# A change to a kernel

A Trainium2 kernel in raw Bass. Each change is traced through the code before it is run; then its result is given, and at the end why.

## The inputs

From the reference program:

~~~python
D_MODEL = 1024
BATCH = 1
SEQ = 512
DEPTH = 1
N_MEM = 256
Q_BLOCK = 128
RMS_EPS = 1e-6
NEG_INF = -1e30
ROPE_THETA = 10000.0
POS_OFFSET_MAX = 1024
DIFF_HEADS = 8
DIFF_HALF_DIM = 32
DIFF_V_DIM = 2 * DIFF_HALF_DIM
DIFF_QK_WIDTH = DIFF_HEADS * 2 * DIFF_HALF_DIM
DIFF_WIDTH = DIFF_HEADS * DIFF_V_DIM
MLA_HEADS = 8
MLA_Q_RANK = 256
MLA_KV_RANK = 128
MLA_NOPE_DIM = 64
MLA_ROPE_DIM = 32
MLA_QK_DIM = MLA_NOPE_DIM + MLA_ROPE_DIM
MLA_V_DIM = 64
MLA_WIDTH = MLA_HEADS * MLA_V_DIM
MIX_WIDTH = DIFF_WIDTH + MLA_WIDTH
IN_SPLITS = (DIFF_QK_WIDTH,
             2 * DIFF_QK_WIDTH,
             2 * DIFF_QK_WIDTH + DIFF_WIDTH,
             2 * DIFF_QK_WIDTH + DIFF_WIDTH + MLA_Q_RANK,
             2 * DIFF_QK_WIDTH + DIFF_WIDTH + MLA_Q_RANK + MLA_KV_RANK)
IN_PROJ_WIDTH = IN_SPLITS[-1] + MLA_ROPE_DIM
MEM_HEADS = 4
MEM_HEAD_DIM = 128
MEM_WIDTH = MEM_HEADS * MEM_HEAD_DIM
N_GROUPS = 4
EXPERTS_PER_GROUP = 8
N_EXPERTS = N_GROUPS * EXPERTS_PER_GROUP
def setup_inputs(seed=0):
    out = dict(first_inputs(seed))
    for name, value in second_inputs(seed + 1).items():
        if name != "x":
            out[name + "_2"] = value
    return out
def setup_inputs(seed=0):
    import zlib
    import numpy as np
    out = dict(_drawn_inputs(seed))
    spreads = {}
    factors = {'diff_lambda_q2': 3.245,
     'diff_lambda_k2': 7.009,
     'norm_cross_g': 8.0,
     'norm_mem_g': 5.101,
     'b_group_router': 5.846,
     'b_expert_router': 3.158,
     'ln_mix_2': 3.029,
     'ln_ffn_2': 2.937,
     'ln_mem_2': 8.0,
     'gdn_norm_2': 5.245,
     'swa_sinks_2': 35.524,
     'ln_kv_2': 8.0}
    for name, (base, spread) in spreads.items():
        noise = np.random.default_rng([zlib.crc32(name.encode()), seed]).standard_normal(out[name].shape)
        drawn = base * np.exp(spread * noise) if base else spread * noise
        out[name] = jnp.asarray(drawn.astype(out[name].dtype))
    for name, factor in factors.items():
        out[name] = (out[name] * factor).astype(out[name].dtype)
    return out
~~~

## The kernel

This version passes the check below. Parts that the changes do not touch are left out, as marked.

~~~python
import math
from collections import defaultdict
from contextlib import ExitStack
import concourse.bass as bass
import numpy as np
from concourse import mybir
F32 = mybir.dt.float32
F32R = mybir.dt.float32r
I32 = mybir.dt.int32
U32 = mybir.dt.uint32
ALU = mybir.AluOpType
ACT = mybir.ActivationFunctionType
AX_X = mybir.AxisListType.X
P = 128
S = 512
# ... lines 16 to 38 left out
GDN_HEADS, GDN_D = 6, 128
# ... lines 40 to 49 left out
CONST = {}
# ... lines 51 to 54 left out
    CONST[_n] = (_w, _k)
# ... lines 56 to 95 left out
        self.sems, self.count, self.seen, self.waited = {}, {}, {}, {}
# ... lines 97 to 100 left out
    def done(self, ins, name, label=None, by=1):
        ins.then_inc(self.sem(name), by)
        self.count[name] = self.count.get(name, 0) + by
        if label is not None:
            self.seen[name, label] = self.count[name]
# ... lines 106 to 109 left out
    def need(self, eng, name, label):
        self.wait(eng, name, self.plan[name, label])
    def step(self, eng, ins, name, label=None):
        self.done(ins, name, label)
        self.wait(eng, name, self.count[name])
def program(nc, a, plan):
    with ExitStack() as ctx:
        ev = Events(nc, ctx, plan)
        done, need, step = ev.done, ev.need, ev.step
        at = [16512]
# ... lines 120 to 136 left out
        SCI, _ = place("scratch_as_int", [P, 2, S], I32, sc_at)
        G, g_at = place("g", [P, 24, S], F32)
        GR, _ = place("g_as_split", [P, 24, S], F32R, g_at)
        GI, _ = place("g_as_int", [P, 24, S], I32, g_at)
        CB, _ = place("consts", [P, CONST_W], F32)
        VB, _ = place("vectors", [P, VEC_W], F32)
        ROOTS, _ = place("roots", [P, 64], F32)
        LB, _ = place("lists", [P, LISTS_W], F32)
        COL, col_at = place("columns", [P, 96], F32)
        COLI, _ = place("columns_as_int", [P, 96], I32, col_at)
        COLU, _ = place("columns_as_uint", [P, 96], U32, col_at)
        pairs = [ctx.enter_context(nc.psum_tensor(f"ps_pair{i}", [P, 2, 512], F32)) for i in range(2)]
        ps_t = [ctx.enter_context(nc.psum_tensor(f"ps_turn{i}", [P, 512], F32)) for i in range(2)]
        ps_o, ps_m = (ctx.enter_context(nc.psum_tensor(n, [P, 512], F32)) for n in ("ps_out", "ps_shared"))
        ps_lin, ps_s = ([q[:, i, :] for i in range(2)] for q in pairs)
        def const(name, rows=P):
            o, w = CONST[name]
            return CB[0:rows, o:o + w]
        def col(i, rows=slice(0, P)):
# ... lines 156 to 160 left out
        ident = const("ident")
# ... lines 162 to 201 left out
            def tensor(self, pe):
                for j in range(self.nt):
                    self.tensor_tile(pe, j)
                    for stage in self.beside.get(j, ()):
                        stage.tensor(pe)
            def early(self, j, n0, n1):
                def tensor(pe):
                    self.tensor_steps(pe, j, n0, n1)
                    self.begun[j] = n1
# ... lines 211 to 278 left out
            def tensor(self, pe):
                pass
            def scalar(self, act):
                split_high(act, self.t)
            def vector(self, dve):
                split_low(dve, self.t)
# ... lines 285 to 311 left out
                def scalar(act):
                    self.wait_tile(act, k)
                    done(act.activation(self.sq_tile(k), self.src(k), ACT.Square), "norm_act", (self.name, "sq", k))
                def vector(dve):
                    need(dve, "norm_act", (self.name, "sq", k))
                    if k:
                        step(dve, dve.tensor_tensor(self.sq_tile(0), self.sq_tile(0), self.sq_tile(k), ALU.add),
                             "norm_dve", (self.name, "sum"))
# ... lines 320 to 364 left out
            def scalar(self, act):
                if not self.roots_of:
                    self.scalar_squares(act)
                    self.scalar_root(act)
                self.scalar_high(act)
# ... lines 370 to 397 left out
            def vector(self, dve):
                if not self.roots_of:
                    self.vector_squares(dve)
                    self.vector_root(dve)
                self.vector_out(dve)
# ... lines 403 to 427 left out
            def tensor(self, pe):
                if not self.roots_of:
                    self.tensor_sum(pe)
                self.tensor_spread(pe)
# ... lines 432 to 445 left out
            def tensor(self, pe):
                pass
            def scalar(self, act):
                self.waits(act)
                for k in range(self.kt):
                    done(act.activation(self.high(k), self.src(k), ACT.Copy), "split_act", (self.name, k))
# ... lines 452 to 458 left out
                def scalar(act):
                    self.wait_each(act, k)
                    done(act.activation(self.high(k), self.src(k), ACT.Copy), "split_act", (self.name, k))
                def vector(dve):
                    self.wait_each(dve, k)
                    need(dve, "split_act", (self.name, k))
                    done(dve.tensor_tensor(self.low(k), self.src(k), self.high(k).bitcast(F32), ALU.subtract),
                         "split_dve", (self.name, k))
# ... lines 467 to 473 left out
            def tensor(self, pe):
                pass
            def scalar(self, act):
                for k in range(self.kt):
                    self.wait_src(act, k)
                    self.higher(act, k)
            def vector(self, dve):
                for k in range(self.kt):
                    self.lower(dve, k)
# ... lines 483 to 497 left out
            def scalar(self, act):
                for k in range(KT):
                    self.wait_src(act, k)
                    self.higher(act, k)
                    self.norm.square(act, k)
            def vector(self, dve):
                for k in range(KT):
                    self.lower(dve, k)
                    self.norm.add_square(dve, k)
# ... lines 507 to 516 left out
                def vector(dve):
                    self.lower(dve, KT - 1)
                    self.norm.add_square(dve, KT - 1)
# ... lines 520 to 543 left out
        class On:
            def __init__(self, tensor=None, scalar=None, vector=None, gpsimd=None, sync=None):
                nothing = lambda eng: None
                self.tensor, self.scalar, self.vector = tensor or nothing, scalar or nothing, vector or nothing
                self.gpsimd, self.sync = gpsimd or nothing, sync or nothing
# ... lines 549 to 576 left out
            def vector(self, dve):
                pass
# ... lines 579 to 645 left out
                def vector(dve):
                    if here(n - 1):
                        self.dve_probs(dve, n - 1)
                    if here(n):
                        self.dve_max(dve, n)
                return On(tensor=tensor, scalar=scalar, vector=vector)
            def scored(self, n):
                def tensor(pe):
                    if n == 0:
                        self.wait_scores(pe)
                    self.pe_scores(pe, n)
# ... lines 657 to 845 left out
        class HeadNorm:
            def __init__(self, name, tiles, src, parts, scale, finish, wait_src, scratch, wait_tile=None, banks=None):
# ... lines 848 to 877 left out
                def scalar(act):
                    need(act, "hn_pe", (self.name, "sum", self.tiles - 1))
                    done(act.activation(self.root, ps_m[0:self.rows, :], ACT.Sqrt, bias=col(C_EPS, slice(0, self.rows)),
                                        scale=self.scale), "hn_act", (self.name, "root"))
                def vector(dve):
                    need(dve, "hn_act", (self.name, "root"))
                    step(dve, dve.reciprocal(self.root, self.root), "hn_dve", (self.name, "rstd"))
# ... lines 885 to 899 left out
                def vector(dve):
                    need(dve, "hn_pe", (self.name, "spread", k))
                    self.finish(dve, k, self.bank(k)[:, :], (self.name, k))
# ... lines 903 to 949 left out
            def tensor(self, pe):
                pass
            def vector(self, dve):
                for part in range(2):
                    self.part(part).vector(dve)
# ... lines 955 to 997 left out
            def scalar(self, act):
                for part in range(2):
                    self.part_scalar(act, part)
        ropes = {"n": 0}
        class Rope:
            def __init__(self, name, tiles, rows, perm, cos, sin, waits):
# ... lines 1004 to 1016 left out
            def scalar(self, act):
                pass
# ... lines 1019 to 1036 left out
                def tensor(pe):
                    self.waits(pe, k)
                    claim(pe)
                    done(pe.matmul(ps_m[r, :], self.perm[r, r], x, start=True, stop=True), "rope_pe", (self.name, k))
                    held.append(("rope_dve", (self.name, "swap", k)))
# ... lines 1042 to 1094 left out
        n_ckv.total, n_ckv.at = H[:, 6, :], 4
# ... lines 1096 to 1098 left out
        def causal_pv(v, heads_per_tile=2):
            def pv(h):
                rows = slice(64 * (h % 2), 64 * (h % 2) + 64)
# ... lines 1102 to 1111 left out
        diff.banks = pairs[1:]
# ... lines 1113 to 1176 left out
            def scalar(act):
                turn.scalar(act)
                need(act, "rope_dve", ("mla_q", 0))
                done(act.copy(keys_at[h][64:96], ROPED[64:96]), "mla_act", "keys")
# ... lines 1181 to 1208 left out
        mla = Attention("mla", MLA_HEADS, "causal", MLA_QK ** -0.5,
# ... lines 1210 to 1214 left out
                        wait_out=lambda e: need(e, "att_pe", ("values", diff.h0 + DIFF_HEADS - 1)),
# ... lines 1216 to 1267 left out
                def vector(dve):
                    need(dve, "hn_pe", ("diff", "spread", k))
                    diff_gain(dve, k, ps_m[:, :], ("diff", k))
# ... lines 1271 to 1476 left out
        def router_vector(dve):
            st = lambda ins, label=None: step(dve, ins, "route_dve", label)
            ts, tt = dve.tensor_scalar, dve.tensor_tensor
            wide = lambda f, n: f.to_broadcast([P, QT, n])
# ... lines 1481 to 1582 left out
        rows = slice(0, SLOTS)
# ... lines 1584 to 1612 left out
        for kind, b in macros:
# ... lines 1614 to 1727 left out
        def mem2_take(act, i):
# ... lines 1729 to 1734 left out
            act.copy(dest, ps_lin[i % 2][:, 0:NMEM]).then_inc(mem2_taken, 1)
# ... lines 1736 to 1746 left out
        def mem2_turn_take(act, l):
            act.wait_ge(mem2_done, MEM2_DONE.index(("turn", l)) + 1)
            act.copy(G[:, 22 + l, :], ps_s[0]).then_inc(mem2_taken, 1)
# ... lines 1750 to 1853 left out
        def moe_scalar(act):
            act.sem_inc(e_taken, 1)
            act.sem_inc(e_free, 1)
            for kind, b in macros:
                if kind == "gate":
                    act.wait_ge(piece_done, served[b, 1])
                    act.activation(SG[b % 2], ps_gu[b % 2][rows, 0:256], ACT.Silu).then_inc(m_silu, 1)
                elif kind == "turn":
                    act.wait_ge(h_turned, b + 1)
                    act.copy(HT[:, b % 2, :], ps_gu[b % 2][:, 256:384]).then_inc(h_taken, 1)
                elif kind == "down":
# ... lines 1865 to 1869 left out
                    act.copy(YB[:, b % 2, :], ps_y[b % 2][:, :]).then_inc(y_taken, 1)
# ... lines 1871 to 1874 left out
                else:
                    extras = n_extra(act)
                    act.wait_ge(y_stored[0], 16 * (X_AT // 2))
                    with act.Fori(0, extras) as j:
                        act.wait_ge(extra_free, 3 * j + 5)
                        act.activation(SG[0], ps_gu[0][rows, 0:256], ACT.Silu).then_inc(e_silu, 1)
                        act.wait_ge(e_h_turned, j + 1)
                        act.copy(HT[:, 0, :], ps_gu[0][:, 256:384]).then_inc(e_h_taken, 1)
                        act.wait_ge(extra_free, 3 * j + 6)
                        act.wait_ge(e_free, j + 1)
                        act.copy(YB[:, 0, :], ps_y[0][:, :]).then_inc(e_taken, 1)
# ... lines 1886 to 1970 left out
                step(pool, pool.tensor_tensor(X[:, k, :], X[:, k, :], R_FINAL1, ALU.mult), "final1_pool")
# ... lines 1972 to 1978 left out
        fl.append(On(tensor=moe_tensor, scalar=moe_scalar, vector=moe_vector, gpsimd=moe_gpsimd))
# ... lines 1980 to 1986 left out
        GC, KDEC, GLAST, NGAM, GAM, SSK, MM, MKG, RINV, EQ, SSO = (tab(176 + 24 * n) for n in range(11))
# ... lines 1988 to 2063 left out
        def roots_tensor(pe):
            need(pe, "comb_dve", "roots")
            for n, bank, at_ in (("mix0", ps_m, 4), ("final1", ps_s[0], 0)):
                for i in range(QT):
                    last = pe.matmul(bank[:, i * P:(i + 1) * P], ROOTS[:, at_ + i:at_ + i + 1].to_broadcast([P, P]),
                                     ident, start=True, stop=True)
# ... lines 2070 to 2077 left out
        fl.append(On(tensor=combine_tensor, scalar=combine_scalar, vector=combine_vector))
# ... lines 2079 to 2091 left out
        INCT = G[:, 18, 0:P]
        halves = ((0, 3), (3, 6))
        pair = lambda bank: bank[:, 0:3 * P].rearrange("p (h c) -> p h c", c=P)
# ... lines 2095 to 2100 stand in the diff
        as_ch = lambda f: f.rearrange("p (c h) -> p c h", h=GDN_HEADS)
        is_conv = lambda j: FIRST_K <= j < FIRST_Z
        def gdn_act(act, j, t, out):
# ... lines 2104 to 2126 left out
                                                       in1=acc, op0=ALU.mult, op1=ALU.add), "conv_dve", j)
            return On(vector=vector)
        def gates_vector(dve):
# ... lines 2130 to 2135 stand in the diff
            st(tt(as_ch(BETA), BA[:, :, 0:GDN_HEADS], r12, ALU.mult), "b")
            st(tt(as_ch(GATE), BA[:, :, GDN_HEADS:2 * GDN_HEADS], r12, ALU.mult))
            st(tt(as_ch(GATE), as_ch(GATE), DT_ROW.unsqueeze(1).to_broadcast([P, QT, GDN_HEADS]), ALU.add))
# ... lines 2139 to 2185 left out
        att_mem0.banks = pairs[1:]
        LOW, HIGH, HALF = flat(AF, 0, 15), flat(AF, 24, 8), flat(H, 0, 6)
        LT, TT, UU, CM = ([six_of(HIGH, n), six_of(LOW, n), six_of(HIGH, n)] for n in range(4))
        RR = [six_of(HIGH, 4), six_of(LOW, 4), six_of(LOW, 7)]
        INT = [six_of(HALF, 2), six_of(HALF, 3), six_of(LOW, 8)]
        KG = [six_of(HALF, 0), six_of(LOW, 5), six_of(LOW, 9)]
# ... lines 2192 to 2197 stand in the diff
        tokens = lambda c: slice(c * P, (c + 1) * P)
        qT, kT, vT = ((lambda h, c, n=n: G[:, n + h, tokens(c)]) for n in (0, GDN_HEADS, 2 * GDN_HEADS))
        chain_banks = [ps_t, ps_s, ps_t, ps_t]
        state_banks = (ps_o, ps_m)
        first_last = lambda q: range(*halves[q])
        end_of = {0: None, 2: 0, 3: 2}
        def three(pe, bank, q, lhs, rhs, label):
# ... lines 2205 to 2210 stand in the diff
            done(last, "c_pe", label)
        def three_scaled(dve, q, out, in0, scalar, in1, op0, op1, label):
            for n, h in enumerate(first_last(q)):
                done(dve.scalar_tensor_tensor(out=out(h), in0=in0(n, h), scalar=scalar(h), in1=in1(n, h), op0=op0,
                                              op1=op1), "c_dve", label)
        def decay(c, banks, free):
            def tensor(pe):
                need(pe, "gate_dve", "incl")
                for q in range(2):
                    need(pe, *free(q))
                    three(pe, banks[q], q, lambda h: col_of(GATE, c, h).to_broadcast([P, P]), lambda h: INCT, ("e", c, q))
# ... lines 2222 to 2232 left out
            def scalar(act):
                for q in range(2):
                    need(act, "c_dve", ("e", c, q))
                    h0, h1 = halves[q]
                    done(act.activation(INT[c][:, h0:h1, :], INT[c][:, h0:h1, :], ACT.Exp), "c_act", ("e", c, q))
# ... lines 2238 to 2242 left out
        def query_norm(h, bank, free):
            return square_norm("q", h, lambda c: qT(h, c), FIRST_Q + h, EQ, bank, free)
# ... lines 2245 to 2275 left out
            step(dve, dve.tensor_scalar(EQ, EQ, EPS, GDN_D * EPS, ALU.add, ALU.mult), "c_dve", "eq")
        def products(c, free):
            banks = chain_banks[c]
            def tensor(pe):
                for q in range(2):
                    need(pe, *free(q))
                    if q == 0 and c == 0:
                        need(pe, "conv_act", FIRST_K + GDN_HEADS - 1)
                    three(pe, banks[q], q, lambda h: kT(h, c), lambda h: kT(h, c), ("kk", c, q))
            def vector(dve):
# ... lines 2286 to 2292 stand in the diff
                for q in range(2):
                    need(dve, "c_pe", ("kk", c, q))
                    need(dve, "c_act", ("e", c, q))
                    three_scaled(dve, q, lambda h: LT[c][:, h, :], lambda n, h: pair(banks[q])[:, n, :],
# ... lines 2297 to 2361 stand in the diff
                for q in range(2):
                    need(pe, *free(q))
                    if c == 0:
# ... lines 2365 to 2374 left out
        def rows_in(c, name, banks, free):
            src, dest, scale, made = {"KG": (kT, KG[c], MKG, ("c_dve", "mkg")),
# ... lines 2377 to 2383 left out
            def vector(dve):
# ... lines 2385 to 2392 left out
                for q in range(2):
                    need(dve, "c_pe", (name, c, q))
                    h0, h1 = halves[q]
                    done(dve.tensor_tensor(dest[:, h0:h1, :], pair(banks[q]), by_cols(scale, c, q), ALU.mult), "c_dve",
                         (name, c, q))
            return On(tensor=tensor, vector=vector)
        def from_state(c):
            def tensor(pe):
                for q in range(2):
                    need(pe, *(("c_act", ("S", 0, q)) if c == 1 else ("c_dve", ("S", c - 1, q))))
                    three(pe, state_banks[q], q, lambda h: kT(h, c), lambda h: ST[:, h, :], ("kS", c, q))
            def vector(dve):
                for q in range(2):
                    need(dve, "c_pe", ("kS", c, q))
                    need(dve, "c_dve", ("VR", c, q))
                    three_scaled(dve, q, lambda h: VR[c][:, h, :], lambda n, h: pair(state_banks[q])[:, n, :],
                                 lambda h: col_of(NGAM, c, h), lambda n, h: VR[c][:, h, :], ALU.mult, ALU.add,
                                 ("rhs", c, q))
            return On(tensor=tensor, vector=vector)
# ... lines 2412 to 2417 stand in the diff
                        need(pe, "norm_act", ("q", "square", GDN_HEADS - 1))
                    three(pe, state_banks[q], q, lambda h: RR[c][:, h, :], lambda h: VR[c][:, h, :], ("x", c, q))
            def scalar(act):
                for q in range(2):
                    h0, h1 = halves[q]
                    need(act, "c_pe", ("x", c, q))
                    done(act.copy(VR[c][:, h0:h1, :], pair(state_banks[q])), "c_act", ("x", c, q))
            return On(tensor=tensor, scalar=scalar)
        def next_state(c):
            def tensor(pe):
                for q in range(2):
                    need(pe, "c_act", ("x", c, q))
                    need(pe, "c_dve", ("KG", c, q))
                    three(pe, state_banks[q], q, lambda h: KG[c][:, h, :], lambda h: VR[c][:, h, :], ("kv", c, q))
            def scalar(act):
                for q in range(2):
                    if c == 0:
                        h0, h1 = halves[q]
# ... lines 2436 to 2448 left out
        def read_state(c, free):
            def tensor(pe):
                for q in range(2):
                    need(pe, *free(q))
                    need(pe, *(("c_act", ("S", 0, q)) if c == 1 else ("c_dve", ("S", c - 1, q))))
                    three(pe, out_banks[q][0], q, lambda h: qT(h, c), lambda h: ST[:, h, :], ("qS", c, q))
# ... lines 2455 to 2461 left out
        def outputs(c, free):
            def bank(q):
# ... lines 2464 to 2470 left out
            def vector(dve):
                for q in range(2):
                    if c:
                        need(dve, "c_pe", ("in", c, q))
                        need(dve, "c_act", ("qS", c, q))
                        h0, h1 = halves[q]
                        done(dve.tensor_tensor(INT[c][:, h0:h1, :], G[:, h0:h1, tokens(c)], pair(bank(q)), ALU.add), "c_dve",
                             ("o", c, q))
            def scalar(act):
                for q in range(2):
                    h0, h1 = halves[q]
# ... lines 2482 to 2490 left out
        def normed(c):
            def vector(dve):
# ... lines 2493 to 2498 left out
                for q in range(2):
                    ss = cols_of(SSO, c, q)
                    h0, h1 = halves[q]
                    need(dve, "c_act", ("std", c, q))
                    step(dve, dve.reciprocal(ss, ss), "c_dve")
                    done(dve.tensor_tensor(INT[c][:, h0:h1, :], INT[c][:, h0:h1, :], by_cols(SSO, c, q), ALU.mult), "c_dve",
                         ("normed", c, q))
            def scalar(act):
                for q in range(2):
                    ss = cols_of(SSO, c, q)
                    need(act, "c_dve", ("mean", c, q))
                    done(act.activation(ss, ss, ACT.Sqrt), "c_act", ("std", c, q))
            return On(vector=vector, scalar=scalar)
        def gated(c):
            def tensor(pe):
                for q in range(2):
                    need(pe, "c_dve", ("normed", c, q))
                    three_turned(pe, out_turned(c, q), q, lambda h: INT[c][:, h, :], ("tr", c, q))
            def vector(dve):
                for q in range(2):
                    h0, h1 = halves[q]
# ... lines 2520 to 2526 left out
        def gate_silu(h):
            def scalar(act):
                wait_evac(act, BASE["gdnin"] + FIRST_Z + h)
                done(act.activation(Z[:, h, :], Z[:, h, :], ACT.Silu), "z_act", h)
            return On(scalar=scalar)
        def out0_feed(k0, k1, cs, src, waits, label):
            at_ = lambda f, k: f[:, k0 + k:k1 + k, cs]
            def scalar(act):
                waits(act)
                done(act.activation(at_(AR, 0), src, ACT.Copy), "feed_act", label)
# ... lines 2537 to 2543 left out
        def feed_early(k0, k1):
# ... lines 2545 to 2551 left out
        def feed_late(q):
            h0, h1 = halves[q]
            return out0_feed(h0, h1, slice(3 * P, S), Z[:, h0:h1, 3 * P:S], lambda e: need(e, "c_dve", ("z", 3, q)),
                             ("late", q))
        beside, middle = defaultdict(list), defaultdict(list)
        chunk_steps = []
        def at_tile(j, *stages):
            beside[j] += stages
            chunk_steps.extend(stages)
        def in_tile(j, *stages):
            middle[j] += stages
            chunk_steps.extend(stages)
        gate_read = lambda q: ("gate_dve", "ngam")
        mem0_out = lambda o: ("att_act", ("out", att_mem0.o0 + o))
        key_squared = lambda h: ("norm_act", ("k", "square", h))
        query_squared = lambda h: ("norm_act", ("q", "square", h))
        at_tile(0, mix0_roots, On(scalar=gates_scalar, vector=gates_vector))
        at_tile(1, On(tensor=sums_tensor, scalar=sums_scalar, vector=sums_vector))
        at_tile(2, decay(0, state_banks, gate_read), att_mem0.scored(0))
        at_tile(3, decay(1, state_banks, lambda q: ("c_dve", ("e", 0, q))), att_mem0.weighed(0))
        at_tile(4, att_mem0.turned_over(0), att_mem0.scored(1))
        at_tile(5, key_norm(0, ps_m, ("c_dve", ("e", 1, 1))),
                On(tensor=lambda pe: need(pe, "c_dve", ("e", 1, 0))), att_mem0.summed(0), att_mem0.weighed(1))
        at_tile(6, key_norm(1, ps_m, key_squared(0)), att_mem0.turned_over(1), att_mem0.scored(2))
        at_tile(7, key_norm(2, ps_m, key_squared(1)), att_mem0.summed(1), att_mem0.weighed(2))
        at_tile(8, key_norm(3, ps_m, key_squared(2)), att_mem0.turned_over(2), att_mem0.scored(3))
        at_tile(9, key_norm(4, ps_o, mem0_out(0)), On(tensor=lambda pe: need(pe, *key_squared(3))),
                att_mem0.summed(2), att_mem0.weighed(3))
        at_tile(10, key_norm(5, ps_o, key_squared(4)), att_mem0.turned_over(3))
# ... lines 2581 to 2604 stand in the diff
        for j in range(FIRST_K, FIRST_Z):
            beside[j].append(convolve(j))
        fl.append(Linear("gdnin", hi, lo, n_mix0.ready, gdn_act, gdn_dve, beside=beside, middle=middle))
        def lin_read(q):
            return "c_dve", ("z", 0, q)
        def gdnin_read(pe):
            wait_stage_evac(pe, "gdnin")
# ... lines 2612 to 2650 stand in the diff
            scores_read.append(("c_dve", ("z", QT - 1, 1)))
        fl += steps + [On(tensor=handed_on)]
        chunk_steps += steps
# ... lines 2654 to 2720 left out
        def copy_raw(act, n, t, out):
# ... lines 2722 to 2724 left out
            act.copy(raw_of(n), out).then_inc(raw_copied, 1)
# ... lines 2726 to 2728 left out
        def swap_and_join(x, n):
            swapped = SC[:, n % 2, :]
            def tensor(pe):
# ... lines 2732 to 2736 left out
                pe.matmul(ps_m[:, :], const("perm_swa"), raw_of(n), start=True, stop=True).then_inc(raw_swapped, 1)
            def vector(dve):
                dve.wait_ge(raw_swapped, n + 1)
                dve.tensor_tensor(swapped, ps_m[:, :], sin_s, ALU.mult).then_inc(swap_signed, 1)
# ... lines 2741 to 2755 left out
        def window_mask(dve):
            need(dve, "norm_pe", ("kv", "sum"))
            dve.tensor_scalar(MINUS_SINKS, vec("sinks", 0, SWA_HEADS), -1.0, None, ALU.mult).then_inc(tables_made, 1)
            dve.tensor_copy(SINK_PAIRS.rearrange("p (h a) -> p h a", a=2),
                            vec("sinks", 0, SWA_HEADS).unsqueeze(2).to_broadcast([P, SWA_HEADS, 2])).then_inc(tables_made, 1)
# ... lines 2761 to 2792 left out
        class HeadPairs:
            def group(self, n):
                return (*HEAD_PAIRS[n // 2], n % 2)
            def rows(self, r):
# ... lines 2797 to 2846 left out
            def dve_max(self, dve, n):
# ... lines 2848 to 2856 left out
                for r in range(2):
                    dve.wait_ge(pair_scored, 4 * n + 3 + r)
                    for a_ in range(2):
                        part, h = self.score(r, a_), 2 * c + r
# ... lines 2861 to 2903 left out
            def act_turn(self, act, n):
                for r in range(2):
# ... lines 2906 to 2908 left out
                    act.copy(self.turned(n, r), ps_t[r][:, :]).then_inc(pair_copied, 1)
# ... lines 2910 to 2929 left out
            def act_out(self, act, n):
                if n % 2:
# ... lines 2932 to 2934 left out
                    act.activation(hi2(OUT_ORDER[n // 2]), ps_o[:, :], ACT.Copy).then_inc(pair_high, 1)
            def dve_out(self, dve, n):
                if n % 2:
                    k = OUT_ORDER[n // 2]
                    dve.wait_ge(pair_high, n // 2 + 1)
                    dve.tensor_tensor(lo2(k), ps_o[:, :], hi2(k).bitcast(F32), ALU.subtract).then_inc(pair_low, 1)
# ... lines 2941 to 3047 left out
def _constants():
# ... lines 3049 to 3056 left out
    pair = lambda i, j, s: (i // (2 * s) == j // (2 * s)) & ((i // s) % 2 == 1) & ((j // s) % 2 == 0)
# ... lines 3058 to 3122 left out
        at = 0
# ... lines 3124 to 3146 left out
~~~

## The check

Each version is built for the chip and then run in the instruction-level simulator with its race detector on. The run must end, and the outputs must be finite and agree with the reference within bounds. A version can fail by a data race, a semaphore race, a deadlock, NaN or inf, wrong values, a read of memory that it has not written, or a refusal by the build. The simulator fills memory that was never written with NaN and refuses most reads of bytes that still belong to an earlier tile. The race detector takes semaphore waits and drains, with what follows from them, as order. Queue order serves between TensorE's matmuls and transposes, except in the row-tile case below; on another engine it does not order a compute instruction's write after an earlier compute instruction's read, whatever the distance. It also counts as data races, when nothing orders them, two engines on one PSUM bank and 32-partition quadrant, reads included; two matmuls from different row tiles of one tiling mode into one bank and quadrant; and two Pool instructions in which different Q7 cores both read or both write the same 16 partitions, the cores being counted from each operand's start partition. A wait on an engine's compute instruction covers its earlier compute instructions. Most reads of SBUF or PSUM bytes last written under another tensor's name are refused, padding included.

## Change 1, to the kernel above

~~~diff
--- before.py
+++ after.py
@@ -2095,6 +2095,15 @@
         wide = lambda c_, n=GDN_HEADS: c_.unsqueeze(1).to_broadcast([P, n, P])
         level = lambda l: CB[:, CONST["levels"][0] + l * P:CONST["levels"][0] + (l + 1) * P]
         LEVELS = 7
+        JOIN, BLK = LEVELS - 1, P // 2
+        blocks_of = lambda b: slice(BLK * b, BLK * b + BLK)
+        pair_c = lambda bank, n: bank[:, n * 3 * BLK:(n + 1) * 3 * BLK].rearrange("p (h c) -> p h c", c=BLK)
+        both_c = lambda bank: bank[:, 0:6 * BLK].rearrange("p (n h c) -> p n h c", n=2, c=BLK)
+        half_of = lambda buf, n: buf.rearrange("p h c -> p (h c)")[:, n * GDN_HEADS * BLK:(n + 1) * GDN_HEADS * BLK].rearrange(
+            "p (h c) -> p h c", c=BLK)
+        LEVEL_BLKS = G[:, 18, P:P + JOIN * BLK].rearrange("p (l c) -> p l c", c=BLK)
+        IDENT_BLKS = G[:, 19, 440:440 + BLK]
+        wide_c = lambda f: f.unsqueeze(1).to_broadcast([P, GDN_HEADS, BLK])
         col_of = lambda f, c, h: f[:, GDN_HEADS * c + h:GDN_HEADS * c + h + 1]
         cols_of = lambda f, c, q: f[:, GDN_HEADS * c + 3 * q:GDN_HEADS * c + 3 * q + 3]
         by_cols = lambda f, c, q: cols_of(f, c, q).unsqueeze(2).to_broadcast([P, 3, P])
@@ -2130,6 +2139,9 @@
             st = lambda ins, label=None: step(dve, ins, "gate_dve", label)
             ts, tt = dve.tensor_scalar, dve.tensor_tensor
             st(tt(INCT, const("upper"), ident, ALU.add), "incl")
+            levels_ = CB[:, CONST["levels"][0]:CONST["levels"][0] + JOIN * P].rearrange("p (l c) -> p l c", c=P)
+            st(tt(LEVEL_BLKS, levels_[:, :, 0:BLK], levels_[:, :, BLK:P], ALU.add))
+            st(tt(IDENT_BLKS, ident[:, 0:BLK], ident[:, BLK:P], ALU.add))
             dve.wait_ge(ba_done, QT)
             need(dve, "comb_dve", "roots")
             r12 = ROOTS[:, 4:8].unsqueeze(2).to_broadcast([P, QT, GDN_HEADS])
@@ -2192,6 +2204,10 @@
         VR = [six_of(HALF, 1), six_of(LOW, 6), six_of(flat(H, 6, 2), 0)]
         for bufs in (LT, TT, UU, CM, RR, INT, KG, VR):
             bufs.append(bufs[0])
+        TC, RC = ([half_of(buf, n) for buf in TT] for n in range(2))
+        TR = [buf.rearrange("p h c -> p (h c)").rearrange("p (n h c) -> p n h c", n=2, c=BLK) for buf in TT]
+        UC, LC = ([half_of(buf, n) for buf in UU] for n in range(2))
+        CC = [[half_of(buf, n) for n in range(2)] for buf in CM]
         ST = six_of(flat(SC, 0, 2), 0)
         junk = lambda c, h: vT(h, c)
         Z = AF[:, Z_AT:Z_AT + GDN_HEADS, :]
@@ -2205,6 +2221,13 @@
             for n, h in enumerate(first_last(q)):
                 last = pe.matmul(pair(bank)[:, n, :], lhs(h), rhs(h), start=True, stop=True)
             done(last, "c_pe", label)
+        def three_blocks(pe, bank, q, part, lhs, rhs):
+            for n, h in enumerate(first_last(q)):
+                for b in range(2):
+                    rows = blocks_of(b)
+                    moved = ident[rows, rows] if rhs is None else rhs[rows, h, :]
+                    last = pe.matmul(pair_c(bank, part)[rows, n, :], lhs[rows, h, :], moved, start=True, stop=True)
+            return last
         def three_turned(pe, bank, q, src, label):
             for n, h in enumerate(first_last(q)):
                 last = pe.transpose(pair(bank)[:, n, :], src(h), ident)
@@ -2286,7 +2309,8 @@
                 if c == 1:
                     dve.wait_ge(tile_done, GDNIN_DONE)
                 elif c:
-                    need(dve, "c_pool", ("C", end_of[c], LEVELS - 1))
+                    need(dve, "c_pe", ("UR", end_of[c], JOIN, 1))
+                    need(dve, "c_act", ("RR", end_of[c]))
                 else:
                     need(dve, *att_mem0.last)
                 need(dve, "c_dve", "mm")
@@ -2297,65 +2321,110 @@
                                  lambda h: col_of(MM, c, h), lambda n, h: INT[c][:, h, :], ALU.mult, ALU.mult,
                                  ("LT", c, q))
                 need(dve, "c_dve", ("LT", c, 1))
-                if c == 3:
-                    need(dve, "c_pe", ("x", 0, 1))
-                step(dve, dve.scalar_tensor_tensor(out=RR[c], in0=LT[c], scalar=-1.0, in1=wide(level(0)), op0=ALU.mult,
-                                                   op1=ALU.mult), "c_dve")
-                step(dve, dve.tensor_tensor(RR[c], RR[c], wide(ident), ALU.add), "c_dve", ("R", c, 0, 0))
+                for b in range(2):
+                    rows = blocks_of(b)
+                    step(dve, dve.tensor_copy(LC[c][rows], LT[c][rows, :, rows]), "c_dve")
+                step(dve, dve.scalar_tensor_tensor(out=RC[c], in0=LC[c], scalar=-1.0, in1=wide_c(LEVEL_BLKS[:, 0, :]),
+                                                   op0=ALU.mult, op1=ALU.mult), "c_dve")
+                step(dve, dve.tensor_tensor(RC[c], RC[c], wide_c(IDENT_BLKS), ALU.add), "c_dve", ("R", c, 0, 0))
+                if c < 3:
+                    done(dve.memset(RR[c][BLK:P, :, 0:BLK], 0.0), "c_dve", ("zero", c))
                 ev.seen["c_dve", ("R", c, 0, 1)] = ev.seen["c_dve", ("R", c, 0, 0)]
             def gpsimd(pool):
                 need(pool, "c_dve", ("R", c, 0, 0))
                 masked(pool, c, 1)
+                masked(pool, c, 2)
                 pool.tensor_tensor(INT[c], INT[c], wide(ident), ALU.add).then_inc(diagonal_added, 1)
             return On(tensor=tensor, vector=vector, gpsimd=gpsimd)
         def masked(pool, c, l):
-            if l > 1:
-                need(pool, "c_pe", ("U", c, l - 1, 1))
-            elif c > 1:
-                need(pool, "c_pe", ("U", end_of[c], LEVELS - 1, 1))
-            done(pool.tensor_tensor(CM[c], LT[c], wide(level(l)), ALU.mult), "c_pool", ("C", c, l))
-        def turned_root(c, l):
+            if l > 2:
+                need(pool, "c_pe", ("U", c, l - 2, 1))
+            done(pool.tensor_tensor(CC[c][l % 2], LC[c], wide_c(LEVEL_BLKS[:, l, :]), ALU.mult), "c_pool", ("C", c, l))
+        def turned_root(c):
             banks = chain_banks[c]
             def tensor(pe):
                 for q in range(2):
-                    need(pe, "c_dve", ("R", c, l, q))
-                    three_turned(pe, banks[q], q, lambda h: RR[c][:, h, :], ("T", c, l, q))
+                    need(pe, "c_dve", ("R", c, 0, q))
+                    last = three_blocks(pe, banks[q], q, 0, RC[c], None)
+                    done(last, "c_pe", ("T", c, q))
             def scalar(act):
                 for q in range(2):
                     h0, h1 = halves[q]
-                    need(act, "c_pe", ("T", c, l, q))
-                    if l == 0 and c == 0:
+                    need(act, "c_pe", ("T", c, q))
+                    if c == 0:
                         need(act, *att_mem0.last)
-                    done(act.copy(TT[c][:, h0:h1, :], pair(banks[q])), "c_act", ("T", c, l, q))
+                    done(act.copy(TC[c][:, h0:h1, :], pair_c(banks[q], 0)), "c_act", ("T", c, q))
             return On(tensor=tensor, scalar=scalar)
         def step_u(c, l):
             banks = chain_banks[c]
             def tensor(pe):
                 need(pe, "c_pool", ("C", c, l))
                 for q in range(2):
-                    need(pe, "c_act", ("T", c, l - 1, q))
-                    three(pe, banks[q], q, lambda h: CM[c][:, h, :], lambda h: TT[c][:, h, :], ("U", c, l, q))
+                    need(pe, *(("c_act", ("T", c, q)) if l == 1 else ("c_dve", ("R", c, l - 1, q))))
+                    last = three_blocks(pe, banks[q], q, 0, CC[c][l % 2], TC[c])
+                    done(last, "c_pe", ("U", c, l, q))
             def scalar(act):
                 for q in range(2):
                     h0, h1 = halves[q]
                     need(act, "c_pe", ("U", c, l, q))
-                    done(act.copy(UU[c][:, h0:h1, :], pair(banks[q])), "c_act", ("U", c, l, q))
+                    done(act.copy(UC[c][:, h0:h1, :], pair_c(banks[q], 0)), "c_act", ("U", c, l, q))
             def gpsimd(pool):
-                if l < LEVELS - 1:
-                    masked(pool, c, l + 1)
+                if l + 2 < JOIN:
+                    masked(pool, c, l + 2)
             return On(tensor=tensor, scalar=scalar, gpsimd=gpsimd)
         def step_r(c, l):
             banks = chain_banks[c]
             def tensor(pe):
                 for q in range(2):
                     need(pe, "c_act", ("U", c, l, q))
-                    three(pe, banks[q], q, lambda h: UU[c][:, h, :], lambda h: RR[c][:, h, :], ("UR", c, l, q))
+                    three_blocks(pe, banks[q], q, 0, RC[c], UC[c])
+                    last = three_blocks(pe, banks[q], q, 1, UC[c], RC[c])
+                    done(last, "c_pe", ("UR", c, l, q))
             def vector(dve):
                 for q in range(2):
                     h0, h1 = halves[q]
                     need(dve, "c_pe", ("UR", c, l, q))
-                    done(dve.tensor_tensor(RR[c][:, h0:h1, :], RR[c][:, h0:h1, :], pair(banks[q]), ALU.subtract), "c_dve",
-                         ("R", c, l, q))
+                    done(dve.tensor_tensor(TR[c][:, :, h0:h1, :], TR[c][:, :, h0:h1, :], both_c(banks[q]), ALU.subtract),
+                         "c_dve", ("R", c, l, q))
+            return On(tensor=tensor, vector=vector)
+        def join_u(c):
+            banks = chain_banks[c]
+            def tensor(pe):
+                for q in range(2):
+                    need(pe, "c_dve", ("R", c, JOIN - 1, q))
+                    for n, h in enumerate(first_last(q)):
+                        last = pe.matmul(pair_c(banks[q], 0)[BLK:P, n, :], LT[c][0:BLK, h, BLK:P], TC[c][0:BLK, h, :], start=True,
+                                         stop=True)
+                    done(last, "c_pe", ("U", c, JOIN, q))
+            def scalar(act):
+                for q in range(2):
+                    h0, h1 = halves[q]
+                    need(act, "c_pe", ("U", c, JOIN, q))
+                    done(act.copy(UC[c][BLK:P, h0:h1, :], pair_c(banks[q], 0)[BLK:P]), "c_act", ("U", c, JOIN, q))
+                if c == 3:
+                    need(act, "c_pe", ("x", 0, 1))
+                for b in range(2):
+                    rows = blocks_of(b)
+                    need(act, "c_dve", ("R", c, JOIN - 1, 1))
+                    done(act.copy(RR[c][rows, :, rows], RC[c][rows]), "c_act", ("RR", c))
+            return On(tensor=tensor, scalar=scalar)
+        def join_r(c):
+            banks = chain_banks[c]
+            def tensor(pe):
+                for q in range(2):
+                    need(pe, "c_act", ("U", c, JOIN, q))
+                    for n, h in enumerate(first_last(q)):
+                        last = pe.matmul(pair_c(banks[q], 0)[0:BLK, n, :], UC[c][BLK:P, h, :], RC[c][BLK:P, h, :], start=True,
+                                         stop=True)
+                    done(last, "c_pe", ("UR", c, JOIN, q))
+            def vector(dve):
+                if c == 3:
+                    need(dve, "c_pe", ("x", 0, 1))
+                for q in range(2):
+                    h0, h1 = halves[q]
+                    need(dve, "c_pe", ("UR", c, JOIN, q))
+                    done(dve.tensor_scalar(RR[c][0:BLK, h0:h1, BLK:P], pair_c(banks[q], 0)[0:BLK], -1.0, None, ALU.mult),
+                         "c_dve", ("R", c, JOIN, q))
             return On(tensor=tensor, vector=vector)
         def inner(c, banks, free):
             def tensor(pe):
@@ -2412,6 +2481,8 @@
         def solved(c):
             def tensor(pe):
                 for q in range(2):
+                    need(pe, "c_dve", ("zero", c % 3))
+                    need(pe, "c_act", ("RR", c))
                     need(pe, "c_dve", ("R", c, LEVELS - 1, q))
                     need(pe, "c_dve", ("rhs" if c else "VR", c, q))
                     if c == 0:
@@ -2581,24 +2652,16 @@
         at_tile(11, att_mem0.summed(3), On(scalar=key_roots_scalar, vector=key_roots_vector))
         last_turn = ("turn_act", turns["n"] - 1)
         at_tile(12, products(0, lambda q: last_turn))
-        at_tile(13, turned_root(0, 0))
-        in_tile(14, step_u(0, 1))
-        at_tile(14, step_r(0, 1))
-        in_tile(15, turned_root(0, 1))
-        at_tile(15, step_u(0, 2))
-        in_tile(16, step_r(0, 2))
-        at_tile(16, turned_root(0, 2))
-        in_tile(17, step_u(0, 3))
-        at_tile(17, query_norm(0, ps_o, key_squared(5)), step_r(0, 3))
-        in_tile(18, turned_root(0, 3))
-        at_tile(18, On(tensor=lambda pe: need(pe, *mem0_out(1))), query_norm(1, ps_m, query_squared(0)), step_u(0, 4))
-        in_tile(19, step_r(0, 4))
-        at_tile(19, query_norm(2, ps_o, query_squared(1)), turned_root(0, 4))
-        in_tile(20, step_u(0, 5))
-        at_tile(20, query_norm(3, ps_m, query_squared(2)), step_r(0, 5))
-        in_tile(21, turned_root(0, 5))
-        at_tile(21, query_norm(4, ps_o, query_squared(3)), step_u(0, 6))
-        in_tile(22, step_r(0, 6))
+        at_tile(13, turned_root(0))
+        for l in range(1, JOIN):
+            in_tile(13 + l, step_u(0, l))
+            at_tile(13 + l, *([query_norm(0, ps_o, key_squared(5))] if l == 4 else []),
+                    *([On(tensor=lambda pe: need(pe, *mem0_out(1))), query_norm(1, ps_m, query_squared(0))] if l == 5 else []),
+                    step_r(0, l))
+        in_tile(19, join_u(0))
+        at_tile(19, query_norm(2, ps_o, query_squared(1)), join_r(0))
+        at_tile(20, query_norm(3, ps_m, query_squared(2)))
+        at_tile(21, query_norm(4, ps_o, query_squared(3)))
         at_tile(22, query_norm(5, ps_m, query_squared(4)), rows_in(0, "KG", ps_s, lambda q: att_mem0.last))
         in_tile(23, rows_in(0, "VR", ps_s, lambda q: ("c_dve", ("KG", 0, q))))
         at_tile(23, inner(0, ps_s, lambda q: ("c_dve", ("VR", 0, q))), On(vector=query_roots_vector))
@@ -2612,39 +2675,38 @@
         both = (1, 2)
         steps = [On(tensor=gdnin_read), decay(2, ps_lin, lambda q: ("c_dve", ("kq", 0, q))),
                  products(1, lambda q: ("c_dve", ("kq", 0, q))), products(2, lambda q: ("c_dve", ("R", 0, LEVELS - 1, q))),
-                 solved(0), rows_in(1, "KG", ps_lin, lambda q: ("c_dve", ("e", 2, q))), turned_root(1, 0),
-                 rows_in(1, "VR", ps_lin, lambda q: ("c_dve", ("KG", 1, q))), turned_root(2, 0), next_state(0),
+                 solved(0), rows_in(1, "KG", ps_lin, lambda q: ("c_dve", ("e", 2, q))), turned_root(1),
+                 rows_in(1, "VR", ps_lin, lambda q: ("c_dve", ("KG", 1, q))), turned_root(2), next_state(0),
                  gate_silu(0), gate_silu(1)]
         between = {
-            (1, "r"): [rows_in(2, "KG", ps_lin, lambda q: ("c_dve", ("VR", 1, q))), gate_silu(2), gate_silu(3)],
-            (1, "t"): [rows_in(2, "VR", ps_lin, lambda q: ("c_dve", ("KG", 2, q))), gate_silu(4), gate_silu(5)],
+            (1, "u"): [rows_in(2, "KG", ps_lin, lambda q: ("c_dve", ("VR", 1, q))), gate_silu(2), gate_silu(3)],
+            (1, "r"): [rows_in(2, "VR", ps_lin, lambda q: ("c_dve", ("KG", 2, q))), gate_silu(4), gate_silu(5)],
             (2, "u"): [inner(1, ps_lin, lambda q: ("c_dve", ("VR", 2, q)))],
-            (2, "t"): [inner(2, ps_lin, lambda q: ("c_dve", ("kq", 1, q)))],
+            (2, "r"): [inner(2, ps_lin, lambda q: ("c_dve", ("kq", 1, q)))],
             (3, "u"): [outputs(0, lambda q: ("c_dve", ("kq", 2, q)))],
             (3, "r"): [normed(0)],
             (4, "u"): [gated(0)],
-            (4, "t"): [decay(3, ps_lin, lin_read)],
+            (4, "r"): [decay(3, ps_lin, lin_read)],
             (5, "u"): [rows_in(3, "KG", ps_lin, lambda q: ("c_dve", ("e", 3, q)))],
-            (5, "t"): [rows_in(3, "VR", ps_lin, lambda q: ("c_dve", ("KG", 3, q)))],
-            (6, "u"): [from_state(1)],
+            (5, "r"): [rows_in(3, "VR", ps_lin, lambda q: ("c_dve", ("KG", 3, q)))],
         }
-        for l in range(1, LEVELS):
-            for kind, made in (("u", step_u), ("r", step_r), ("t", turned_root)):
-                if l < LEVELS - 1 or kind != "t":
-                    steps += [made(c, l) for c in both]
-                    steps += between.get((l, kind), [])
+        for l in range(1, JOIN):
+            for kind, made in (("u", step_u), ("r", step_r)):
+                steps += [made(c, l) for c in both]
+                steps += between[l, kind]
+        steps += [*map(join_u, both), from_state(1), *map(join_r, both)]
         lin_free = lambda c: lambda q: (("c_dve", ("VR", 3, 0)) if q == 0 else ("c_dve", ("kq", 3, 0))) if c == 1 else \
             ("c_dve", ("z", c - 1, q))
         other_free = lambda c: lambda q: (("c_dve", ("VR", 3, 1)) if q == 0 else ("c_dve", ("kq", 3, 1))) if c == 1 else \
             ("c_dve", ("o", c - 1, q))
-        u, r, t = step_u, step_r, turned_root
+        u, r = step_u, step_r
         steps += [products(3, lambda q: ("c_dve", ("R", 2, LEVELS - 1, q))), solved(1),
-                  inner(3, ps_s, lambda q: ("c_dve", ("R", 1, LEVELS - 1, q))), read_state(1, lin_free(1)), t(3, 0),
-                  next_state(1), outputs(1, other_free(1)), u(3, 1), from_state(2), r(3, 1), normed(1), t(3, 1), solved(2),
-                  u(3, 2), gated(1), r(3, 2), read_state(2, lin_free(2)), t(3, 2), next_state(2), u(3, 3),
-                  outputs(2, other_free(2)), r(3, 3), from_state(3), t(3, 3), normed(2), u(3, 4), gated(2),
-                  r(3, 4), read_state(3, lin_free(3)), t(3, 4), feed_early(6, 8), u(3, 5), feed_early(0, 2), r(3, 5), feed_early(2, 4), t(3, 5),
-                  feed_early(4, 6), u(3, 6), r(3, 6), solved(3), outputs(3, other_free(3)), normed(3), gated(3), feed_late(0),
+                  inner(3, ps_s, lambda q: ("c_dve", ("R", 1, LEVELS - 1, q))), read_state(1, lin_free(1)), turned_root(3),
+                  next_state(1), outputs(1, other_free(1)), u(3, 1), from_state(2), r(3, 1), normed(1), solved(2),
+                  u(3, 2), gated(1), r(3, 2), read_state(2, lin_free(2)), next_state(2), u(3, 3),
+                  outputs(2, other_free(2)), r(3, 3), from_state(3), normed(2), u(3, 4), gated(2),
+                  r(3, 4), read_state(3, lin_free(3)), feed_early(6, 8), u(3, 5), feed_early(0, 2), r(3, 5), feed_early(2, 4),
+                  feed_early(4, 6), join_u(3), join_r(3), solved(3), outputs(3, other_free(3)), normed(3), gated(3), feed_late(0),
                   feed_late(1)]
         def handed_on(pe):
             held.append(("c_act", ("x", QT - 1, 1)))
~~~

### Trace

1. Inventory, in diff order.
 - Names: `JOIN` = 6, `BLK` = 64; views `pair_c`, `both_c`, `half_of`; tables `LEVEL_BLKS` in G[:,18,128:512] and `IDENT_BLKS` in G[:,19,440:504].
 - `gates_vector`: two adds fill the tables.
 - `TC`/`RC` are halves of TT, `UC`/`LC` halves of UU, `CC` two halves of CM; `three_blocks` is new.
 - `products`: new waits, LC copies, RC built, zero of RR's lower-left block; Pool makes C for l = 1 and 2.
 - `masked`, `turned_root`, `step_u`, `step_r` go to 64-wide blocks; `join_u`, `join_r` are new.
 - `solved` gains the "zero" and "RR" waits.
 - Schedules for chunk 0 and for chunks 1 to 3 are rewritten.

2. Shapes. A six is [P,6,128] = 768 columns, so each half is 384 = 6·64. `TR` splits 768 as 2·6·64, with n = 0 equal to TC and n = 1 equal to RC. `both_c` is 384 columns = 2·3·64 in one bank of 512. Its n = 0 is `pair_c(bank, 0)` (0:192) and n = 1 is `pair_c(bank, 1)` (192:384). They match.

3. Tables. `LEVEL_BLKS` needs 6·64 = 384 columns: 128 + 384 = 512, beside INCT at 0:128. The last `tab` starts at 176 + 240 = 416 and with 24 columns ends at 440, so `IDENT_BLKS` does not meet it even if tab lies in tile 19. Other users of those G bytes stand in omitted lines. Both writes are `step`s under G's own name before any product; Pool reads `LEVEL_BLKS` after `("R", c, 0, 0)`, which DVE raises later. The sum of the two column halves is right for levels 0 to 5, because each block pair of span at most 64 stays inside one 64-block.

4. Is the algebra kept? Old: U = CᵀT, R −= UᵀR, T = Rᵀ. New part 1 is `UC`ᵀ`RC` = R C R, and part 0 is `RC`ᵀ`UC` = Rᵀ Cᵀ T, the transpose of that. Part 0 is subtracted from TC and part 1 from RC. The first T comes from RCᵀ·ident block. Correct.

5. Join. R is upper, since x = RRᵀ·VR solves a lower system. `join_u` gives LT[0:64,64:128]ᵀ·T00 on partitions 64:128. `join_r` gives UCᵀ·RC[64:128] = R00·C01·R11 on 0:64, and `tensor_scalar` by −1 puts it in RR[0:64,:,64:128]. The diagonal blocks come from ACT. Level 6 covers that whole block, so using LT unmasked loses nothing.

6. Is RR whole before `solved`? Lower-left is a memset for c < 3. RR[3] is RR[0], whose lower-left is never rewritten, and `("zero", c % 3)` asks for label 0. The diagonal waits on `("RR", c)`, whose label holds the second copy's count. Upper-right waits on `("R", c, 6, q)`. All four blocks are covered.

7. Row tiles. `three_blocks` sends b = 0 from rows 0:64 to partitions 0:64 and b = 1 from 64:128 to 64:128, so quadrants are disjoint. `join_u` goes from row tile 0 to partitions 64:128, where row tile 64 wrote before. Its wait on `("R", c, 5, q)` follows DVE's wait on `("UR", c, 5, q)`, so those matmuls have completed. `join_r` goes from row tile 64 to partitions 0:64 after `("U", c, 6, q)` on ACT, itself after that order. No unordered pair.

8. PSUM readers. Trip l = 1: PE waits `("T", c, q)` (ACT has read), writes part 0; ACT copies U; `step_r` waits `("U", c, 1, q)` and overwrites parts 0 and 1; DVE reads. Trip l = 3 begins with `("R", c, 2, q)`, so DVE has left the bank. l = 5 is the same. In `join_u` ACT reads only written partitions 64:128. Each `start=True` clears bits, not data, and nothing accumulates, so part 0 survives part 1.

9. SBUF hazards in the loop. DVE writes TR for q after UR(q), past every PE read of those three heads. ACT rewrites UC after U(l,q), which PE issued after UR(l−1,q); matmuls complete in program order. C: l = 1 uses half 1, l = 2 half 0. `step_u(l)` calls `masked(l+2)`, which waits for U(l,1) before overwriting half l%2; the last is l = 3 making C5. Every C1 to C5 exists.

10. Reuse by chunk 2 of chunk 0's HIGH buffers. The old wait on Pool's last C and `masked`'s wait for c > 1 are gone. DVE now waits `("UR", 0, 6, 1)` on PE. PE had waited C(0,5), so Pool's reads of LC are done, and its reads of LT, TC, CC and UC precede. ACT's read of RC is covered by `("RR", 0)`. Pool's and ACT's writes for chunk 2 follow through R(2,0). Chunk 3 repeats this with end_of = 2.

11. Chunk 1 in LOW. DVE now also writes LOW 1 and LOW 2 at `products(1)`, earlier than ACT did. `dve.wait_ge(tile_done, GDNIN_DONE)` already guards DVE's LT and RR writes at LOW 0 and 4, either side of them. All sit behind the last projection tile.

12. Could ACT's RC[1] read race with the later `out0_feed` writes on ACT, as queue order does not serve there? PE's `solved(1)` waits `("RR", 1)`, and ACT waits `("x", 1, q)` before the feeds. That chain orders it.

13. RR[3] against `solved(0)`: the removed DVE wait on `("x", 0, 1)` is back in `join_r`, and ACT has it in `join_u`. No write to RR[3] occurs in `products(3)`, since the memset is skipped.

14. DVE neighbours in `products`: copies and both RC ops are `step`s; LT is waited first. `join_u` reads RC after `("R", c, 5, 1)`, which covers q = 0.

15. Bank handover: `products(2)` waits R(0,6,q), `products(3)` R(2,6,q), `inner(3)` R(1,6,q), with `LEVELS - 1` = 6 = `JOIN`; `join_r` makes all. ACT's bank read precedes `join_r`.

16. Deadlock. Chunk 0 runs at tiles 14 to 18 for l = 1 to 5 and joins at 19; query norms stay at 17 to 22 with their waits. `between` has all ten keys for l = 1..5. `from_state(1)` needs S(0), made earlier by `next_state(0)`. No stage waits on a later one in the printed lists. The feed, rows and inner lines left out cannot be checked for old labels.

17. Operands. The 64-row matmul operands start at 0 or 64, and outputs likewise. `TR[...]` has three free dimensions, the first PSUM-paired input likewise, with one PSUM input only. Pool touches no PSUM and starts at partition 0, so its cores keep their partitions.

18. Weighing. No fault found. The riskiest access is the reuse of RC[0], LC[0] and CC[0] by chunk 2 without the old Pool waits; `need(dve, "c_pe", ("UR", end_of[c], JOIN, 1))` with the RR wait closes it. The residue is the unseen occupants of G tile 18 beyond column 128. The forecast is a pass.

Verdict before the run: it passes the check (chance of passing: 82 in 100).

### Result

The version passed the check. It also gave the right result on a Trainium2 chip.

## Why change 1 passed

A near version failed with a data race:

~~~text
RaceCondition: Serialization hazard (Pool instruction with Q7 core 4 reading SBUF partitions 64-79 then Pool instruction with Q7 core 0 reading SBUF partitions 64-79): the earlier instruction is Pool instruction #83 and engine Pool is only synchronized with Pool instructions through #82 when the current instruction issues; two Q7 cores both reading, or both writing, the same 16 SBUF partitions at the same time can corrupt data and hang the Pool engine (seen on trn2 hardware). Make the Pool engine wait for the earlier instruction's completion before it issues the current one.
Earlier instruction:
[cut]
~~~

From that version to this one (the hunks that bear on the fault; 2 others are left out):

~~~diff
--- before.py
+++ after.py
@@ -2102,5 +2102,7 @@
         half_of = lambda buf, n: buf.rearrange("p h c -> p (h c)")[:, n * GDN_HEADS * BLK:(n + 1) * GDN_HEADS * BLK].rearrange(
             "p (h c) -> p h c", c=BLK)
-        wide_c = lambda c_, b, n=GDN_HEADS: c_[blocks_of(b), blocks_of(b)].unsqueeze(1).to_broadcast([BLK, n, BLK])
+        LEVEL_BLKS = G[:, 18, P:P + JOIN * BLK].rearrange("p (l c) -> p l c", c=BLK)
+        IDENT_BLKS = G[:, 19, 440:440 + BLK]
+        wide_c = lambda f: f.unsqueeze(1).to_broadcast([P, GDN_HEADS, BLK])
         col_of = lambda f, c, h: f[:, GDN_HEADS * c + h:GDN_HEADS * c + h + 1]
         cols_of = lambda f, c, q: f[:, GDN_HEADS * c + 3 * q:GDN_HEADS * c + 3 * q + 3]
@@ -2138,4 +2140,7 @@
             ts, tt = dve.tensor_scalar, dve.tensor_tensor
             st(tt(INCT, const("upper"), ident, ALU.add), "incl")
+            levels_ = CB[:, CONST["levels"][0]:CONST["levels"][0] + JOIN * P].rearrange("p (l c) -> p l c", c=P)
+            st(tt(LEVEL_BLKS, levels_[:, :, 0:BLK], levels_[:, :, BLK:P], ALU.add))
+            st(tt(IDENT_BLKS, ident[:, 0:BLK], ident[:, BLK:P], ALU.add))
             dve.wait_ge(ba_done, QT)
             need(dve, "comb_dve", "roots")
@@ -2202,5 +2207,5 @@
         TC, RC = ([half_of(buf, n) for buf in TT] for n in range(2))
         TR = [buf.rearrange("p h c -> p (h c)").rearrange("p (n h c) -> p n h c", n=2, c=BLK) for buf in TT]
-        UC = [half_of(buf, 0) for buf in UU]
+        UC, LC = ([half_of(buf, n) for buf in UU] for n in range(2))
         CC = [[half_of(buf, n) for n in range(2)] for buf in CM]
         ST = six_of(flat(SC, 0, 2), 0)
@@ -2318,11 +2324,10 @@
                 for b in range(2):
                     rows = blocks_of(b)
-                    done(dve.scalar_tensor_tensor(out=RC[c][rows], in0=LT[c][rows, :, rows], scalar=-1.0,
-                                                  in1=wide_c(level(0), b), op0=ALU.mult, op1=ALU.mult), "c_dve",
-                         ("-L", c, b))
-                for b in range(2):
-                    rows = blocks_of(b)
-                    need(dve, "c_dve", ("-L", c, b))
-                    done(dve.tensor_tensor(RC[c][rows], RC[c][rows], wide_c(ident, b), ALU.add), "c_dve", ("R", c, 0, 0))
+                    step(dve, dve.tensor_copy(LC[c][rows], LT[c][rows, :, rows]), "c_dve")
+                step(dve, dve.scalar_tensor_tensor(out=RC[c], in0=LC[c], scalar=-1.0, in1=wide_c(LEVEL_BLKS[:, 0, :]),
+                                                   op0=ALU.mult, op1=ALU.mult), "c_dve")
+                step(dve, dve.tensor_tensor(RC[c], RC[c], wide_c(IDENT_BLKS), ALU.add), "c_dve", ("R", c, 0, 0))
+                if c < 3:
+                    done(dve.memset(RR[c][BLK:P, :, 0:BLK], 0.0), "c_dve", ("zero", c))
                 ev.seen["c_dve", ("R", c, 0, 1)] = ev.seen["c_dve", ("R", c, 0, 0)]
             def gpsimd(pool):
@@ -2331,14 +2336,9 @@
                 masked(pool, c, 2)
                 pool.tensor_tensor(INT[c], INT[c], wide(ident), ALU.add).then_inc(diagonal_added, 1)
-                if c < 3:
-                    done(pool.memset(RR[c][BLK:P, :, 0:BLK], 0.0), "c_pool", ("zero", c))
             return On(tensor=tensor, vector=vector, gpsimd=gpsimd)
         def masked(pool, c, l):
             if l > 2:
                 need(pool, "c_pe", ("U", c, l - 2, 1))
-            for b in range(2):
-                rows = blocks_of(b)
-                done(pool.tensor_tensor(CC[c][l % 2][rows], LT[c][rows, :, rows], wide_c(level(l), b), ALU.mult), "c_pool",
-                     ("C", c, l))
+            done(pool.tensor_tensor(CC[c][l % 2], LC[c], wide_c(LEVEL_BLKS[:, l, :]), ALU.mult), "c_pool", ("C", c, l))
         def turned_root(c):
             banks = chain_banks[c]
~~~

The easiest place to break is Pool's operand start. In a Pool compute instruction the Q7 cores are counted from the start partition of the operand. Each call of the near version's `masked` issued its multiply twice, on `rows` 0:64 and 64:128. In the second multiply core 0 reads partitions 64-79. In a start-0 instruction over 128 partitions those belong to core 4, which is the pair the message prints. Its rule is that Pool must wait for the earlier instruction first.

The cut message numbers the earlier instruction #83 but shows the code of neither. The later one is likely a `masked` multiply at rows 64:128. The earlier one is some full-height Pool instruction; `pool.tensor_tensor(INT[c], INT[c], wide(ident), ALU.add)` is a printed example of that shape.

Here DVE packs the two diagonal blocks into `LC` and the masks into `LEVEL_BLKS`. So `pool.tensor_tensor(CC[c][l % 2], LC[c], wide_c(LEVEL_BLKS[:, l, :]), ALU.mult)` starts at partition 0 and spans all 128. The memset of RR's lower-left block, which starts at 64, moved to DVE, so it cannot set up the write form of the same hazard. Every Pool compute instruction the change leaves in the chain keeps the same core map, and no additional Pool wait is needed there.

The trace in hindsight. The forecast was right. Step 17 decided it: "starts at partition 0, so its cores keep their partitions". It is one clause, and step 18 ranked the reuse of chunk 0's buffers as the riskiest access instead; steps 9 and 10 do close that reuse. Steps 3, 16 and 18 left doubts on omitted lines: other users of G tile 18, and labels in the feed, rows and inner stages. The pass settles these for the simulator's check, and the separate chip run gave the right result.

To carry over. When Pool work is split into blocks of partitions, list each Pool operand's start partition and compare the core map with every earlier Pool instruction that Pool is not yet synchronized with; packing the blocks so that every operand starts at 0 over all 128 partitions keeps one map.
